# A change to a kernel

A Trainium2 kernel in Tile. Each change is traced through the code before it is run; then its result is given, and at the end why.

## The inputs

From the reference program:

~~~python
D_MODEL = 1024
BATCH = 1
SEQ = 512
DEPTH = 1
D_MIX = D_MODEL
D_SSM = D_MIX // 2
SSM_GROUP = 16
N_SSM_GROUPS = D_SSM // SSM_GROUP
SSM_STATE = 64
D_ATTN = D_MIX - D_SSM
HEAD_DIM = 64
N_HEADS = D_ATTN // HEAD_DIM
N_KV_HEADS = 2
KV_REP = N_HEADS // N_KV_HEADS
D_KV = N_KV_HEADS * HEAD_DIM
D_IN = D_SSM + D_ATTN + 2 * D_KV
WINDOW = 128
BLOCK = WINDOW
ROPE_THETA = 500000.0
ROPE_DIM = HEAD_DIM // 4
D_FF = ((8 * D_MODEL // 3 + 255) // 256) * 256
RES_HALF = 0.5
EPS = 1e-6
NEG_INF = -1e30
DT_MIN = 1e-3
DT_MAX = 1e-1
kernel_name = "hymba_s5_swa_sink_macaron"
F32 = jnp.float32
~~~

The reference program's inputs, by name, type and shape:

~~~text
x: float32 [1, 512, 1024]
ffn1_norm: float32 [1, 1024]
ffn1_w_gate: float32 [1, 1024, 2816]
ffn1_w_up: float32 [1, 1024, 2816]
ffn1_w_down: float32 [1, 2816, 1024]
mix_norm: float32 [1, 1024]
w_in: float32 [1, 1024, 1280]
ssm_A_re: float32 [1, 32, 64]
ssm_A_im: float32 [1, 32, 64]
ssm_log_dt: float32 [1, 32]
ssm_B_re: float32 [1, 32, 64, 16]
ssm_B_im: float32 [1, 32, 64, 16]
ssm_C_re: float32 [1, 32, 16, 64]
ssm_C_im: float32 [1, 32, 16, 64]
ssm_D: float32 [1, 512]
ssm_w_glu: float32 [1, 512, 512]
ssm_b_glu: float32 [1, 512]
attn_sinks: float32 [1, 8]
ssm_out_norm: float32 [1, 512]
attn_out_norm: float32 [1, 512]
w_out: float32 [1, 1024, 1024]
ffn2_norm: float32 [1, 1024]
ffn2_w_gate: float32 [1, 1024, 2816]
ffn2_w_up: float32 [1, 1024, 2816]
ffn2_w_down: float32 [1, 2816, 1024]
final_norm: float32 [1024]
~~~

## The kernel

This version passes the check below. Parts that the changes do not touch are left out, as marked.

~~~python
from contextlib import ExitStack
import numpy as np
import concourse.bacc as bacc
import concourse.bass as bass
import concourse.tile as tile
from concourse import mybir
from concourse.bass_utils import run_bass_kernel_spmd
F32 = mybir.dt.float32
F32R = mybir.dt.float32r
I32 = mybir.dt.int32
AF = mybir.ActivationFunctionType
ALU = mybir.AluOpType
AX = mybir.AxisListType
P = 128
D = 1024
L = 512
KT = D // P
DFF = 2816
NF = DFF // P
NG = 32
NP = NG // 2
SC = 16
T = 8
NCH = L // T
NH = 8
HD = 64
HALF = 8
EPS = 1e-6
FGROUPS = {1: ((0, 6), (6, 12), (12, 17), (17, 22)), 2: ((0, 6), (6, 12), (12, 18), (18, 22))}
HEADS = [0, 1, 4, 5, 2, 3, 6, 7]
# ... lines 31 to 36 stand in the diff
         "S4 S0 Q3 E4 S5 S1 S2 E0 E1 S3 E2 T0 Z1 E5 E3 S6 E6 T1 G0 G1 T2 T5 G2 V0 G3 N0 T3 S7 E7 T4 V1 T6 O0 "
         "D0 V2 T7 D1 D2 D3 V3 W0 M0 O1 W1 O2 W2 M1 O3 W3 X0 W4 N1 w2 W5 w0 X1 X2 X3 X4 W6 x0 w1 x1 w4 w3 w5 "
         "X5 X6 x2 w6 W7 x3 X7 x4 w7 x5 x6 x7")
ENGINES = ("higlu1=G hiout00=G loglu1=G loout00=G lowq3=G pt01=V pt11=V pt20=A pt21=V pt30=A pt31=V pt41=V "
         "pt51=V ql1=G ql3=G ro00=G ro02=G ro10=G ro11=V rope83=G s0000=G s0001=G s0010=G s0100=G s0101=G "
         "s1011=G s1111=G y001=A y011=A yh000=V yh100=V yh101=V yh111=V yl000=G yl010=G yl110=G zi0=V zr0=V "
         "zr1=V")
PIO2 = [float.fromhex("0x1.92p+0"), float.fromhex("0x1.fb4p-12"), float.fromhex("0x1.4442d18469899p-24")]
def lay_out(inp):
    g = {n: np.asarray(a, dtype=a.dtype) for n, a in inp.items()}
    c = np.ascontiguousarray
    out = {}
    out["xT"] = c(g["x"].reshape(L, D).T.reshape(KT, P, L))
    def wtiles(w):
        k, m = w.shape
        return w.reshape(k // P, P, m // P, P).transpose(2, 1, 0, 3)
    for i in (1, 2):
        gt = wtiles(g[f"ffn{i}_w_gate"][0])
# ... lines 55 to 60 stand in the diff
    out["gfin"] = c(np.tile(g["final_norm"][None, :], (P, 1)))
    w_in = g["w_in"][0]
    out["wu"] = c(wtiles(w_in[:, :512]))
    wq = w_in[:, 512:1024].reshape(D, 2, 4, HD).transpose(0, 2, 1, 3).reshape(D, 512)
    out["wq"] = c(wq.reshape(4, 2, P, 512).transpose(0, 2, 1, 3))
    out["wkv"] = c(w_in[:, 1024:].reshape(2, 4, P, 256).transpose(0, 2, 1, 3))
    out["wglu"] = c(wtiles(g["ssm_w_glu"][0]).reshape(2, 2, P, 4, P).transpose(0, 2, 1, 3, 4).reshape(2, P, 8, P))
    wo = wtiles(g["w_out"][0]).reshape(4, 2, P, 2, 4, P)
    out["wout"] = c(wo.transpose(3, 0, 2, 1, 4, 5).reshape(2, 4, P, 8, P))
    def cols(v):
        return v.reshape(-1, P).T
# ... lines 72 to 79 left out
    def pairs(a):
        return a.reshape(NP, 2 * 64, SC).transpose(1, 0, 2).reshape(P, NP * SC)
# ... lines 82 to 84 left out
    out["sC"] = c(np.stack([np.concatenate([cre, cim]).reshape(P, 512),
                            np.concatenate([cim, cre]).reshape(P, 512)], axis=1))
    cbd = np.zeros((2, 2, 64, NP, 2, SC), np.float32)
# ... lines 88 to 90 left out
    out["sCbd"] = c(cbd.reshape(2, P, 512).transpose(1, 0, 2))
    dp = np.zeros((P, NG, SC), np.float32)
    dd = g["ssm_D"][0].reshape(NG, SC)
    for ch in range(SC):
        dp[112 + ch, :, ch] = dd[:, ch]
    out["sD"] = c(dp.reshape(P, 512))
    inv = np.float32(500000.0) ** (-np.arange(HALF, dtype=np.float32) * np.float32(2.0) / np.float32(16.0))
    ang = np.arange(L, dtype=np.float32)[:, None] * inv.astype(np.float32)[None, :]
    cs, sn = np.cos(ang.astype(np.float64)), np.sin(ang.astype(np.float64))
    tab = np.concatenate([cs, cs, -sn, sn], axis=1).astype(np.float32)
    tab = tab.reshape(4, P, 32).transpose(1, 0, 2).reshape(P, 128)
# ... lines 102 to 106 left out
    out["cst"] = c(np.concatenate([np.eye(P), np.ones((P, P)), tab, mask, sgn], axis=1).astype(np.float32))
    return out
class Body:
    def __init__(self, ctx, tc, d, out):
        self.tc, self.nc, self.d, self.out = tc, tc.nc, d, out
        self.small = []
        self.engines = dict(kv.split("=") for kv in ENGINES.split())
# ... lines 114 to 120 stand in the diff
        nc = self.nc
        return {"V": nc.vector, "G": nc.gpsimd, "A": nc.scalar}[self.engines.get(key, default)]
    def copy(self, key, out, x, default="A"):
        e = self.eng(key, default)
        (e.copy if e is self.nc.scalar else e.tensor_copy)(out, x)
    def m2(self, dt=F32, name="m2"):
        return self.m2p.tile([P, 512], dt, name=name, tag="m2")
    def ps(self, name="ps"):
        return self.pp.tile([P, 512], F32, name=name, tag="ps")
    def tiny(self, n, name, dt=F32):
        return self.tp.tile([P, n], dt, name=name)
    def weight_tiles(self):
        return (self.wp.tile([P, 1024], F32, name="wraw"), self.wp.tile([P, 1024], F32R, name="whi"),
                self.wp.tile([P, 1024], F32R, name="wlo"))
    def weight_part(self, tiles, src, c0, c1, key=""):
        raw, hi, lo = (t[:, c0:c1] for t in tiles)
        self.nc.sync.dma_start(raw, src[:, c0:c1])
        self.copy("hi" + key, hi, raw)
        self.eng("lo" + key).tensor_tensor(lo, raw, hi.bitcast(F32), op=ALU.subtract)
    def weight(self, src, cols, key=""):
        t = self.weight_tiles()
        self.weight_part(t, src, 0, cols, key)
        return t[1][:, :cols], t[2][:, :cols]
    def mm3(self, out, wh, wl, xh, xl, start, stop):
        mm = self.nc.tensor.matmul
        mm(out, wh, xh, start=start, stop=False)
        mm(out, wh, xl, start=False, stop=False)
        mm(out, wl, xh, start=False, stop=stop)
        if self.small:
            self.small.pop(0)()
    def drain(self):
        while self.small:
            self.small.pop(0)()
    def split_gain(self, x, g):
        nc = self.nc
        hi = self.m2(F32R, "hi")
        nc.scalar.activation(hi, x, AF.Copy, scale=g)
        lo = self.m2(F32R, "lo")
        nc.vector.scalar_tensor_tensor(lo, x, g, hi.bitcast(F32), op0=ALU.mult, op1=ALU.subtract)
        return hi, lo
    def split(self, x):
        nc = self.nc
        hi = self.m2(F32R, "hi")
        nc.scalar.copy(hi, x)
        lo = self.m2(F32R, "lo")
        nc.vector.tensor_tensor(lo, x, hi.bitcast(F32), op=ALU.subtract)
        return hi, lo
    def rsqrt(self, v, n):
# ... lines 169 to 171 left out
        for i in range(3):
# ... lines 173 to 176 left out
            z = self.tiny(n, "rs_y") if i < 2 else self.tp.tile([P, n], F32, name="rs_o", bufs=4)
# ... lines 178 to 180 left out
    def rstd_tok(self, pieces, dim, done):
        nc = self.nc
        pr = self.ps("pr")
        def mm(tt, i):
            nc.tensor.matmul(pr[:, tt:tt + 1], pieces[i][:, tt * P:(tt + 1) * P], self.ones[:, 0:1],
                             start=(i == 0), stop=(i == len(pieces) - 1))
        def last():
            v = self.tiny(4, "rs_v")
            nc.vector.tensor_scalar(v, pr[:, 0:4], 1.0 / dim, EPS, op0=ALU.mult, op1=ALU.add)
            done(self.rsqrt(v, 4))
        for tt in range(4):
            for i in range(len(pieces)):
                self.small.append(lambda tt=tt, i=i: mm(tt, i))
        self.small.append(last)
    def rstd_bcast(self, rtok):
        nc = self.nc
        hi, lo = self.tiny(4, "rb_h", F32R), self.tiny(4, "rb_l", F32R)
        nc.vector.tensor_copy(hi, rtok)
        nc.vector.tensor_tensor(lo, rtok, hi.bitcast(F32), op=ALU.subtract)
        pr = self.ps("prb")
        for n, r in enumerate((hi, lo)):
# ... lines 202 to 206 left out
            nc.tensor.matmul(pr, self.ones_r, dg, start=(n == 0), stop=(n == 1))
        r = self.m2(name="R")
        nc.scalar.copy(r, pr)
# ... lines 210 to 214 left out
        def add(self, x, last=False):
            b = self.b
            sq = b.m2(name="sq")
            b.nc.scalar.activation(sq, x, AF.Square)
            if self.acc is None:
                self.acc = sq
            else:
                b.nc.gpsimd.tensor_tensor(self.acc, self.acc, sq, op=ALU.add)
            if last:
                self.pieces = [self.acc]
    def consts(self):
        nc = self.nc
        self.cst = self.cp.tile([P, 641], F32, name="cst")
        self.gains = self.cp.tile([P, 52], F32, name="gains")
# ... lines 229 to 235 left out
        self.g_ffn1, self.g_mix, self.g_ffn2, self.g_fin = (gs[:, i * 8:i * 8 + 8] for i in range(4))
        self.g_ssm, self.g_attn, self.b_glu = (gs[:, 32 + i * 4:36 + i * 4] for i in range(3))
        self.sinks = gs[:, 44:52]
    def start(self):
        nc = self.nc
        self.prenorm(self.g_ffn1)
        self.x = [self.cp.tile([P, 512], F32, name=f"x{k}") for k in range(KT)]
        src = self.d["wgu1"][0]
        ws = [self.weight_tiles() for _ in range(2)]
        cuts = {0: (0, 2), 2: (2, 5), 5: (5, 8)}
        for k in range(KT):
            nc.sync.dma_start(self.x[k], self.d["xT"][k])
            if k in cuts:
                for gu in range(2):
                    self.weight_part(ws[gu], src[gu].rearrange("p k m -> p (k m)"), cuts[k][0] * P, cuts[k][1] * P)
            self.xg.append(self.split_gain(self.x[k], self.g_ffn1[:, k:k + 1]))
        self.first = [(w[1], w[2]) for w in ws]
    def first_norm(self):
        self.nc.sync.dma_start(self.cst, self.d["cst"])
        self.ones_r = self.cp.tile([P, P], F32R, name="ones_r")
        self.nc.vector.tensor_copy(self.ones_r, self.ones)
        for k in range(KT):
            self.ss.add(self.x[k], last=(k == KT - 1))
        self.norm_tok()
    def warm_up(self):
# ... lines 261 to 263 left out
        nc.scalar.activation(self.tiny(1, "warm"), z[:, 0:1], AF.Silu)
        ps = self.ps("warm")
        for _ in range(8):
            nc.tensor.matmul(ps, z[:, 0:P], z, start=True, stop=True)
    def prenorm(self, g):
        self.xg = []
        self.ss = self.SumSq(self)
        self.next_gain = g
    def prenorm_tile(self, m):
        g = self.next_gain
        if g is not None:
            self.xg.append(self.split_gain(self.x[m], g[:, m:m + 1]))
        self.ss.add(self.x[m], last=(m == KT - 1))
    def norm_tok(self):
        self.rstd_tok(self.ss.pieces, D, lambda r: setattr(self, "rtok", r))
    def norm_bcast(self):
        self.drain()
        self.R = self.rstd_bcast(self.rtok)
    def activate(self, pg, pu):
        nc = self.nc
        g = self.m2(name="g")
        nc.vector.tensor_tensor(g, pg, self.R, op=ALU.mult)
        s = self.m2(name="s")
        nc.scalar.activation(s, g, AF.Silu)
        u = self.m2(name="u")
        nc.vector.tensor_tensor(u, pu, self.R, op=ALU.mult)
        a = self.m2(name="a")
        nc.vector.tensor_tensor(a, s, u, op=ALU.mult)
        return self.split(a)
    def first_pair(self, i, wgu, xg):
        if i == 1:
            ws = self.first
            cuts = [(k, k + 1) for k in range(KT)]
        else:
            ws = [self.weight(wgu[0, gu].rearrange("p k m -> p (k m)"), 1024) for gu in range(2)]
            cuts = [(0, KT - 1), (KT - 1, KT)]
        pair = [self.ps("gu") for _ in range(2)]
        for k0, k1 in cuts:
            if i == 2 and k1 == KT:
                self.norm_tok()
            for (wh, wl), ps in zip(ws, pair):
                for k in range(k0, k1):
                    self.mm3(ps, wh[:, k * P:(k + 1) * P], wl[:, k * P:(k + 1) * P], xg[k][0], xg[k][1],
                             k == 0, k == KT - 1)
        return pair
    def ffn(self, i, next_gain, extra):
        nc = self.nc
        xg = self.xg
        wgu, wd = self.d[f"wgu{i}"], self.d[f"wd{i}"]
        def background():
# ... lines 314 to 320 stand in the diff
            pend = []
            for f in range(f0, f1):
                if f == 0:
                    pend.append(self.first_pair(i, wgu, xg))
                    continue
                pair = []
                for gu in range(2):
                    wh, wl = self.weight(wgu[f, gu].rearrange("p k m -> p (k m)"), 1024)
                    ps = self.ps("gu")
                    for k in range(KT):
                        self.mm3(ps, wh[:, k * P:(k + 1) * P], wl[:, k * P:(k + 1) * P], xg[k][0], xg[k][1],
                                 k == 0, k == KT - 1)
                    pair.append(ps)
                    hook = hooks.get((f, gu))
                    if hook:
                        hook()
                    else:
                        background()
                pend.append(pair)
                while pend and f >= ready:
# ... lines 341 to 348 stand in the diff
                wh, wl = self.weight(wd[m, :, f0:f1].rearrange("p k m -> p (k m)"), nf * P)
                ps = self.ps("dn")
                for j in range(nf):
                    self.mm3(ps, wh[:, j * P:(j + 1) * P], wl[:, j * P:(j + 1) * P], acts[j][0], acts[j][1],
                             j == 0, j == nf - 1)
                nc.vector.scalar_tensor_tensor(self.x[m], ps, 0.5, self.x[m], op0=ALU.mult, op1=ALU.add)
                if last:
                    self.prenorm_tile(m)
                else:
# ... lines 358 to 363 stand in the diff
        steps = []
        def step(f):
            steps.append(f)
            return f
        S = self
        def tt(out, a, b, op, eng=None):
            (eng or V).tensor_tensor(out, a, b, op=op)
# ... lines 371 to 386 left out
        def rint(out, a, scale):
            t = self.tiny(NG, "s_rint")
            ts(t, a, scale, ALU.mult, RND, ALU.add)
            ts(out, t, RND, ALU.subtract)
        def poly(out, r, cs, first):
            p = self.tiny(NG, "s_pl")
            ts(p, r, cs[0], ALU.mult)
            for cc in cs[1:]:
# ... lines 395 to 398 left out
        def exp(out, x):
# ... lines 400 to 412 left out
            tt(k2, k, k1, ALU.subtract)
# ... lines 414 to 419 left out
        prm = cp.tile([P, 3 * NG], F32, name="s_prm")
        are, aim, ldt = (prm[:, i * NG:(i + 1) * NG] for i in range(3))
        ar, ai, er, cs_, sn_, zr, zi = (cp.tile([P, NG], F32, name=f"s_{n}")
                                        for n in ("ar", "ai", "er", "c", "s", "zr", "zi"))
        @step
        def _():
# ... lines 426 to 434 left out
        def _():
# ... lines 436 to 444 left out
            for i, (v, c) in enumerate(((k, -c1), (K, -4096 * c2), (k, -c2), (K, -4096 * c3), (k, -c3))):
# ... lines 446 to 448 left out
            q = t32("q4")
# ... lines 450 to 466 left out
            tt(cs_, a, b, ALU.subtract)
# ... lines 468 to 474 left out
        def _():
# ... lines 476 to 482 left out
            for o, s1, s2, op in ((zr, nr, ai, ALU.add), (zi, ai, nr, ALU.subtract)):
# ... lines 484 to 488 left out
        pr = {n: cp.tile([P, NP], F32, name=f"p_{n}") for n in ("ar", "ai", "er", "c", "s", "zr", "zi")}
        @step
        def _():
            for n, src in (("ar", ar), ("ai", ai), ("er", er), ("c", cs_), ("s", sn_), ("zr", zr), ("zi", zi)):
                v = src.rearrange("p (q g) -> p q g", g=2)
                for g2 in range(2):
                    V.tensor_copy(pr[n][g2 * 64:g2 * 64 + 64], v[g2 * 64:g2 * 64 + 64, :, g2])
        def big(name):
            return cp.tile([P, 4096], F32, name=name, tag="big", bufs=2)
        S.big = big
        aB = big("aB").rearrange("p (r q s c) -> p r q s c", r=2, q=NP, s=T)
        def bc(v, n):
            k = v.shape[1]
            return v.rearrange("p (q o) -> p q o", o=1).broadcast_to([P, k, n])
        def half(t, i):
            return t[:, i * 256:(i + 1) * 256].rearrange("p (q c) -> p q c", q=NP)
        @step
        def _():
            sb = S.m2(name="sB")
            nc.sync.dma_start(sb, d["sB"])
            bre, bim = half(sb, 0), half(sb, 1)
            zrb, zib = bc(pr["zr"], SC), bc(pr["zi"], SC)
            t = S.m2(name="tB")
            t2 = S.m2(name="tB2")
            tt(half(t, 0), bre, zrb, ALU.mult, G)
            tt(half(t, 1), bim, zib, ALU.mult, G)
            tt(aB[:, 0, :, 7], half(t, 0), half(t, 1), ALU.subtract, G)
            tt(half(t2, 0), bim, zrb, ALU.mult, G)
            tt(half(t2, 1), bre, zib, ALU.mult, G)
            tt(aB[:, 1, :, 7], half(t2, 0), half(t2, 1), ALU.add, G)
        def chain_b(s):
            def f():
                arb, aib = bc(pr["ar"], SC), bc(pr["ai"], SC)
                x, y = aB[:, 0, :, s + 1], aB[:, 1, :, s + 1]
                t = S.m2(name="tB")
                t2 = S.m2(name="tB2")
                tt(half(t, 0), x, arb, ALU.mult, G)
                tt(half(t, 1), y, aib, ALU.mult, G)
                tt(aB[:, 0, :, s], half(t, 0), half(t, 1), ALU.subtract, G)
                tt(half(t2, 0), y, arb, ALU.mult, G)
                tt(half(t2, 1), x, aib, ALU.mult, G)
                tt(aB[:, 1, :, s], half(t2, 0), half(t2, 1), ALU.add, G)
            return f
        for s in range(T - 2, -1, -1):
            steps.append(chain_b(s))
        mv = big("matV")
        S.matV = [mv[:, r * 2048:(r + 1) * 2048] for r in range(2)]
        def matv(r, q4):
            def f():
                ps = S.ps("tV")
                for i in range(4):
                    q = q4 * 4 + i
                    nc.tensor.transpose(ps[:, i * P:(i + 1) * P], aB[:, r, q].rearrange("p s c -> p (s c)"), S.ident)
                (nc.scalar.copy if q4 % 2 else V.tensor_copy)(S.matV[r][:, q4 * 512:(q4 + 1) * 512], ps)
            return f
        for r in range(2):
            for q4 in range(4):
                steps.append(matv(r, q4))
# ... lines 547 to 549 left out
        def _():
# ... lines 551 to 556 left out
            st["ps"] = S.ps("qp")
            st["dd"] = dd
            def mm(q, r, c):
                nc.tensor.matmul(st["ps"][:, q * 32:(q + 1) * 32], aB[:, r, q].rearrange("p s c -> p (s c)"),
                                 c[:, q * 32:(q + 1) * 32], start=(r == 0), stop=(r == 1))
            for q in range(NP):
                for r, c in ((0, cr), (1, nci)):
                    S.small.append(lambda q=q, r=r, c=c: mm(q, r, c))
            S.small.append(toep)
        def toep():
            ps, dd = st["ps"], st["dd"]
            qs = S.m2(name="qs")
            tt(qs, ps, dd, ALU.add)
            z = S.m2(name="zero")
            V.memset(z, 0.0)
            nc.sync.dma_start(dz[:, :, T:].rearrange("c g b e -> c g (b e)"),
                              z[0:SC, 0:112].rearrange("p (o x) -> p o x", o=1).broadcast_to([SC, NG, 112]))
# ... lines 574 to 582 stand in the diff
            tt(s2, s, s, ALU.mult)
            tt(cs2, c, s, ALU.mult)
            cn, sn = self.tiny(NP, "q_cn"), self.tiny(NP, "q_sn")
            tt(cn, c2, s2, ALU.subtract)
            ts(sn, cs2, 2.0, ALU.mult)
            a, b, f = self.tiny(NP, "q_a"), self.tiny(NP, "q_b"), self.tiny(NP, "q_f")
            tt(a, cn, cn, ALU.mult)
            tt(b, sn, sn, ALU.mult)
            m = self.tiny(NP, "q_m")
            tt(m, a, b, ALU.add)
            ts(f, m, -0.5, ALU.mult, 1.5, ALU.add)
            co, so = self.tiny(NP, "q_co"), self.tiny(NP, "q_so")
# ... lines 595 to 598 left out
        def _():
            e2, e4, e8 = (self.tiny(NP, f"e{n}") for n in (2, 4, 8))
            tt(e2, pr["er"], pr["er"], ALU.mult)
            tt(e4, e2, e2, ALU.mult)
            tt(e8, e4, e4, ALU.mult)
            G.tensor_copy(S.rho, bc(e8, NCH))
            G.memset(S.rho[:, :, 0:1], 0.0)
            c, s = pr["c"], pr["s"]
            for _ in range(3):
                c, s = square(c, s)
            st["c"], st["s"] = c, s
            G.memset(S.ec[:, :, 0:1], 1.0)
            G.memset(S.es[:, :, 0:1], 0.0)
        def double(n):
            def f():
                c, s = st["c"], st["s"]
                cb, sb = bc(c, n), bc(s, n)
                e, i = S.ec[:, :, 0:n], S.es[:, :, 0:n]
                v = [S.m2(name=f"tE{j}")[:, :NP * n].rearrange("p (q n) -> p q n", q=NP) for j in range(4)]
                tt(v[0], e, cb, ALU.mult, G)
                tt(v[1], i, sb, ALU.mult, G)
                tt(S.ec[:, :, n:2 * n], v[0], v[1], ALU.subtract, G)
                tt(v[2], e, sb, ALU.mult, G)
                tt(v[3], i, cb, ALU.mult, G)
                tt(S.es[:, :, n:2 * n], v[2], v[3], ALU.add, G)
                if 2 * n < NCH:
# ... lines 625 to 627 left out
        while n < NCH:
            steps.append(double(n))
            n *= 2
        @step
        def _():
            S.drain()
            S.matC = big("matC").rearrange("p (g s c) -> p g s c", g=NG, s=T)
            pq = [S.m2(name="sC") for _ in range(2)]
# ... lines 636 to 642 left out
        def chain_c(j):
            def f():
# ... lines 645 to 651 left out
                if j < T:
# ... lines 653 to 656 left out
                    tt(yn, t[0], t[1], ALU.subtract, G)
# ... lines 658 to 660 left out
        for j in range(1, T + 1):
            steps.append(chain_c(j))
        return steps
    def load_matT(self, _):
        self.matT = self.big("matT").rearrange("p (g x) -> p g x", g=NG)
# ... lines 666 to 668 left out
    def mixing(self):
        nc, d = self.nc, self.d
        V, A, G, PE = nc.vector, nc.scalar, nc.gpsimd, nc.tensor
        xg = self.xg
        self.du = self.dp.tile([512, 512], F32, name="du")
        self.U = {}
        self.S = {}
        pu, pq, qs, ks, hold = {}, [], {}, {}, {}
        self.v = self.m2(name="v").rearrange("p (t c) -> p t c", t=4)
        self.kH = [self.m2(F32R, "kH") for _ in range(2)]
        self.kL = [self.m2(F32R, "kL") for _ in range(2)]
# ... lines 680 to 684 left out
        self.attn = [(self.m2(F32R, "ah"), self.m2(F32R, "al")) for _ in range(4)]
# ... lines 686 to 689 left out
        def u_mm(m):
            wh, wl = self.weight(d["wu"][m].rearrange("p k m -> p (k m)"), 1024, f"u{m}")
            pu[m] = self.ps("pu")
            for k in range(KT):
                self.mm3(pu[m], wh[:, k * P:(k + 1) * P], wl[:, k * P:(k + 1) * P], xg[k][0], xg[k][1],
                         k == 0, k == KT - 1)
        def norm(i):
            (self.norm_bcast if i else self.norm_tok)()
        def tok_mm(wname, c, n, nk):
            key = (wname, c)
            if c == 0:
                hold[wname] = [self.ps("pt") for _ in range(4)]
            wh, wl = self.weight(d[wname][c].rearrange("p k m -> p (k m)"), 1024, f"{wname}{c}")
            for kk in range(nk):
                k = c * nk + kk
                for t in range(4):
                    xs = [xg[k][i][:, t * P:(t + 1) * P] for i in range(2)]
                    wsl = slice(kk * n, (kk + 1) * n)
                    o = hold[wname][t][:, 0:n]
                    PE.matmul(o, xs[0], wh[:, wsl], start=(k == 0), stop=False)
                    PE.matmul(o, xs[0], wl[:, wsl], start=False, stop=False)
                    PE.matmul(o, xs[1], wh[:, wsl], start=False, stop=(k == KT - 1))
        def k_out(_):
            for t in range(4):
                r = self.rtok[:, t:t + 1]
                ps = hold["wkv"][t]
                kt = self.tp.tile([P, 2, HD], F32, name="kt", bufs=4)
                A.activation(kt.rearrange("p h e -> p (h e)"), ps[:, 0:P], AF.Copy, scale=r)
                if self.eng(f"v{t}", "A") is A:
                    A.activation(self.v[:, t], ps[:, P:2 * P], AF.Copy, scale=r)
# ... lines 720 to 722 left out
                ks[t] = kt
        def k_t(_):
            ps = self.ps("tk")
            for t in range(4):
                PE.transpose(ps[:, t * P:(t + 1) * P], ks[t].rearrange("p h e -> p (h e)"), self.ident)
            for kv in range(2):
                rows, other = (slice(r * 64, r * 64 + 64) for r in (kv, 1 - kv))
                hi = self.kH[kv].bitcast(F32)
                A.copy(self.kH[kv][rows], ps[rows])
                A.copy(self.kH[kv][other], ps[rows])
                V.tensor_tensor(self.kL[kv][rows], ps[rows], hi[rows], op=ALU.subtract)
        def q_out(t):
# ... lines 735 to 738 left out
            A.activation(q.rearrange("p h e -> p (h e)"), hold["wq"][t], AF.Copy, scale=hold["rq"][:, t:t + 1])
            self.apply_rope(q, t, NH)
            qs[t] = q
        def q_t(t):
# ... lines 743 to 747 left out
            e, src = self.eng(f"ql{t}"), ps
            if e is G:
                src = self.m2(name="qraw")
# ... lines 751 to 756 left out
        def out_half(half, m):
# ... lines 758 to 762 left out
            for k in range(4):
                c = ((m % 2) * 4 + k) * P
                src = (self.s2, self.attn)[half][k]
# ... lines 766 to 769 left out
            self.eng(f"w{m}", "G").tensor_tensor(self.x[m], t, self.x[m], op=ALU.add)
# ... lines 771 to 796 left out
    def apply_rope(self, t, tt, nh):
        V = self.eng(f"rope{nh}{tt}")
# ... lines 799 to 806 left out
    def ssm_state(self, h):
        nc = self.nc
        V, G, PE = nc.vector, nc.gpsimd, nc.tensor
# ... lines 810 to 818 left out
        ec, es, rho = (t[:, h * 8:(h + 1) * 8].rearrange("p q n -> p (q n)") for t in (self.ec, self.es, self.rho))
        t = [self.m2(name=f"ri{i}") for i in range(4)]
        V.tensor_tensor(t[0], pv[0], ec, op=ALU.mult)
        V.tensor_tensor(t[1], pv[1], es, op=ALU.mult)
        V.tensor_tensor(t[2], pv[1], ec, op=ALU.mult)
        V.tensor_tensor(t[3], pv[0], es, op=ALU.mult)
        zr, zi = self.m2(name="zr"), self.m2(name="zi")
        self.eng(f"zr{h}", "G").tensor_tensor(zr, t[0], t[1], op=ALU.add)
        self.eng(f"zi{h}", "G").tensor_tensor(zi, t[2], t[3], op=ALU.subtract)
        wr, wi = self.m2(name="wr"), self.m2(name="wi")
        V.tensor_tensor_scan(wr, rho, zr, 0.0, op0=ALU.mult, op1=ALU.add)
        V.tensor_tensor_scan(wi, rho, zi, 0.0, op0=ALU.mult, op1=ALU.add)
# ... lines 831 to 834 left out
        self.S[h] = []
# ... lines 836 to 846 left out
    def ssm_out(self, h):
        nc = self.nc
        A, V, PE = nc.scalar, nc.vector, nc.tensor
        U = self.U[h]
        yg = self.cp.tile([P, T, 8, SC], F32, name="yg", tag="u4", bufs=2)
        for i in range(2):
            ps = self.ps("py")
# ... lines 854 to 861 left out
            A.activation(yg[:, :, i * 4:(i + 1) * 4].rearrange("p s g c -> p g s c"),
# ... lines 863 to 865 left out
    def ssm_out_t(self, h):
        nc = self.nc
        A, V, PE = nc.scalar, nc.vector, nc.tensor
        yg = self.yg[h]
        for m2 in range(2):
            m = 2 * h + m2
            self.y[m], self.ys[m] = self.m2(name="y"), (self.m2(F32R, "yh"), self.m2(F32R, "yl"))
        for j in range(2):
# ... lines 874 to 878 left out
            for m2 in range(2):
                m = 2 * h + m2
                y, hi, lo = (t[:, j * 256:(j + 1) * 256] for t in (self.y[m], *self.ys[m]))
                sv = lambda t: t.rearrange("p (s n) -> p s n", s=4)
                key = f"{h}{j}{m2}"
                self.copy("yh" + key, sv(hi), pv[:, :, m2])
                self.copy("y" + key, sv(y), pv[:, :, m2], "V")
                self.eng("yl" + key).tensor_tensor(lo, y, hi.bitcast(F32), op=ALU.subtract)
    def glu(self, m):
        nc = self.nc
        if m % 2 == 0:
            self.wg = self.weight(self.d["wglu"][m // 2].rearrange("p k m -> p (k m)"), 1024, f"glu{m // 2}")
        ps = self.ps("glu")
        for k in range(4):
            c = ((m % 2) * 4 + k) * P
            self.mm3(ps, self.wg[0][:, c:c + P], self.wg[1][:, c:c + P], self.ys[k][0], self.ys[k][1], k == 0, k == 3)
        sg = self.m2(name="sg")
        nc.scalar.activation(sg, ps, AF.Sigmoid, bias=self.b_glu[:, m:m + 1])
# ... lines 897 to 899 left out
        self.ss_ssm.add(y2, last=(m == 3))
        self.y2.append(y2)
# ... lines 902 to 916 left out
    def scores(self, i):
        b, half = divmod(i, 2)
        nc = self.nc
        V, PE = nc.vector, nc.tensor
# ... lines 921 to 923 left out
        tiny = lambda n: self.tp.tile([P, 4], F32, name=n, bufs=6)
        mx = tiny("mx")
        sc = []
        for pr in range(2):
            ps = self.ps("sc")
            for j in range(2):
                h = HEADS[half * 4 + pr * 2 + j]
# ... lines 931 to 936 left out
            for j in range(2):
                c = pr * 2 + j
                V.tensor_tensor_reduce(s[:, j * 256:j * 256 + W], ps[:, j * 256:j * 256 + W], mask, 1.0, -3.0e38,
                                       op0=ALU.add, op1=ALU.max, accum_out=mx[:, c:c + 1])
            sc.append(s)
        sink = self.sinks[:, half * 4:half * 4 + 4]
        m, ng, ds = tiny("m"), tiny("ng"), tiny("ds")
        V.tensor_tensor(m, mx, sink, op=ALU.max)
        V.tensor_scalar(ng, m, -1.0, None, op0=ALU.mult)
        V.tensor_tensor(ds, sink, m, op=ALU.subtract)
        self.sc[i] = (sc, ng, ds)
    def softmax(self, i):
        b, half = divmod(i, 2)
        nc = self.nc
        V, A = nc.vector, nc.scalar
        W = P if b == 0 else 2 * P
        sc, ng, ds = self.sc[i]
        tiny = lambda n: self.tp.tile([P, 4], F32, name=n, bufs=6)
        sums, es, den = tiny("sums"), tiny("es"), tiny("den")
        prs = []
        for pr, s in enumerate(sc):
            p = self.m2(name="pr")
            for j in range(2):
                c = pr * 2 + j
                A.activation(p[:, j * 256:j * 256 + W], s[:, j * 256:j * 256 + W], AF.Exp, bias=ng[:, c:c + 1],
                             accum_out=sums[:, c:c + 1])
            prs.append(p)
        A.activation(es, ds, AF.Exp)
        V.tensor_tensor(den, sums, es, op=ALU.add)
        if half == 0:
            self.rec[b] = self.tp.tile([P, NH], F32, name="rec", bufs=4)
        V.reciprocal(self.rec[b][:, half * 4:half * 4 + 4], den)
        self.probs[i] = prs
    def probs_t(self, i):
        b, half = divmod(i, 2)
# ... lines 972 to 975 left out
        for pr, p in enumerate(self.probs[i]):
# ... lines 977 to 982 left out
            self.copy(f"pt{i}{pr}", pt[:, :2 * W], ps[:, :2 * W], "VA"[pr])
            pts.append(pt)
        self.pts[i] = pts
    def values(self, b):
        nc = self.nc
        V, A, PE = nc.vector, nc.scalar, nc.tensor
# ... lines 989 to 991 left out
        for n, h in enumerate(HEADS):
# ... lines 993 to 1001 left out
        A.activation(self.m2(name="sq"), ya, AF.Square, accum_out=self.ssq[:, b:b + 1])
        self.ya[b] = ya
    def attn_out(self, b):
        nc = self.nc
        yn = self.ya[b]
        ps = self.ps("ty")
        for k in range(4):
            nc.tensor.transpose(ps[:, k * P:(k + 1) * P], yn[:, k * P:(k + 1) * P], self.ident)
        for n in range(4):
            k = HEADS[2 * n] // 2
            g = self.g_attn[:, k:k + 1]
            hi, lo = (a[:, b * P:(b + 1) * P] for a in self.attn[k])
# ... lines 1014 to 1035 stand in the diff
        po, xt = {}, {}
        for tb in range(2):
            for c in range(2):
                direct = (tb, c) == (1, 1)
                ps = self.ps("po")
                for k in range(4):
                    xk = self.x[c * 4 + k][:, 256 + tb * P:256 + (tb + 1) * P]
                    o = ps[:, k * P:(k + 1) * P]
                    if direct:
# ... lines 1045 to 1047 left out
                if direct:
                    po[tb, c] = ps
                else:
                    xt[tb, c] = self.m2(name="xt")
                    nc.scalar.copy(xt[tb, c], ps)
        dn = {}
        def down(m, js):
# ... lines 1055 to 1062 stand in the diff
            down(m, range(nf - 1))
        acc = None
        xs = []
        for m in range(KT):
            down(m, range(nf - 1 if m < early else 0, nf))
            x = self.x[m][:, 0:256]
            nc.vector.tensor_tensor(x, dn[m], x, op=ALU.add)
            sq = self.m2(name="sq")[:, 0:256]
            nc.scalar.activation(sq, x, AF.Square)
            xs.append(self.m2(name="xs")[:, 0:256])
            nc.scalar.activation(xs[m], x, AF.Copy, scale=self.g_fin[:, m:m + 1])
            if m == 0:
                acc = sq
            elif m < KT - 1:
                nc.vector.tensor_tensor(acc, acc, sq, op=ALU.add)
        def rstd_t():
            v = self.tiny(2, "rs_v2")
            for tt in range(2):
                pr = self.ps("pr")
                for n, s in enumerate((acc, sq)):
                    ins = nc.tensor.matmul(pr[:, 0:1], s[:, tt * P:(tt + 1) * P], self.ones[:, 0:1],
                                           start=(n == 0), stop=(n == 1))
                nc.vector.tensor_scalar(v[:, tt:tt + 1], pr[:, 0:1], 1.0 / D, EPS, op0=ALU.mult, op1=ALU.add)
            self.rt = self.rsqrt(v, 2)
            return ins
        def bcast_t():
# ... lines 1089 to 1094 left out
            nc.scalar.copy(rb, prb)
            for m in range(KT):
                o = self.m2(name="o")[:, 0:256]
                nc.gpsimd.tensor_tensor(o, xs[m], rb, op=ALU.mult)
                nc.sync.dma_start(self.out[0][m], o)
            return ins
        def rsqrt_scaled(v):
            y = self.tiny(1, "rt_y")
            nc.vector.tensor_scalar(y.bitcast(I32), v.bitcast(I32), -0.5, 1597463007.0, op0=ALU.mult, op1=ALU.add)
            for c in (3.0, 12.0, 768.0):
# ... lines 1105 to 1107 left out
                nc.vector.scalar_tensor_tensor(z, w, c, y, op0=ALU.subtract, op1=ALU.mult)
# ... lines 1109 to 1112 left out
        for tb in range(2):
            t = slice(256 + tb * P, 256 + (tb + 1) * P)
            s = [self.tiny(1, f"rt_s{c}") for c in range(2)]
            for c in range(2):
                direct = (tb, c) in po
                ps = po[tb, c] if direct else self.ps("po")
                cs = slice(c * 512, (c + 1) * 512)
                for j in range(nf):
                    hi, lo = acts[j][0][:, t], acts[j][1][:, t]
                    mm = nc.tensor.matmul
# ... lines 1123 to 1131 stand in the diff
                    nc.vector.tensor_tensor(xn, ps, xt[tb, c], op=ALU.add)
                    ps = xn
                nc.scalar.activation(self.m2(name="sq"), ps, AF.Square, accum_out=s[c])
                if c == 0:
                    v0 = self.tiny(1, "rt_v0")
                    nc.vector.tensor_scalar(v0, s[0], 1.0 / D, EPS, op0=ALU.mult, op1=ALU.add)
                    xg = self.m2(name="xg")
                    nc.vector.tensor_tensor(xg, ps, gb[:, cs], op=ALU.mult)
            v = self.tiny(1, "rt_v")
            nc.vector.scalar_tensor_tensor(v, s[1], 1.0 / D, v0, op0=ALU.mult, op1=ALU.add)
            r = rsqrt_scaled(v)
            o = [self.m2(name="o") for _ in range(2)]
            nc.scalar.activation(o[0], xg, AF.Copy, scale=r)
# ... lines 1145 to 1147 left out
def kernel(**inputs):
    arrs = lay_out(inputs)
    nc = bacc.Bacc("TRN2", target_bir_lowering=False, num_devices=1)
    d = {n: nc.dram_tensor(n, a.shape, F32, kind="ExternalInput").ap() for n, a in arrs.items()}
    out = [nc.dram_tensor("out0", (KT, P, 256), F32, kind="ExternalOutput").ap(),
           nc.dram_tensor("out1", (2, P, D), F32, kind="ExternalOutput").ap()]
    with tile.TileContext(nc, schedule_with_timeline_sim=True) as tc, ExitStack() as ctx:
        b = Body(ctx, tc, d, out)
        b.warm_up()
        b.consts()
# ... lines 1158 to 1164 stand in the diff
~~~

## The check

Each version is built for the chip and then run in the instruction-level simulator with its race detector on. The run must end, and the outputs must be finite and agree with the reference within bounds. A version can fail by a data race, a semaphore race, a deadlock, NaN or inf, wrong values, a read of memory that it has not written, or a refusal by the build. The simulator fills memory that was never written with NaN and refuses most reads of bytes that still belong to an earlier tile. Tile gives a tile its slot at its first write; tiles of one tag take their slots in the order in which the code first writes them, while other ready work may be reordered; a deadlock over slots is found when the kernel is built.

## Change 1, to the kernel above

~~~diff
--- before.py
+++ after.py
@@ -31,6 +31,7 @@
 TAIL_EARLY = 0
 PR_AT = (0, 0, 1)
 PRB_AT = (0, 1, 3)
+NCL = 4
 SCALED = -1.0 / 8192.0
 RND = 12582912.0
 ORDER = ("R0 K0 U1 K1 U0 R1 u0 U2 U3 u1 k0 l0 C0 u2 u3 P0 l1 t0 C1 P1 C2 L0 C3 q0 q3 Y0 q2 q1 Q2 Y1 Z0 Q0 Q1 "
@@ -55,6 +56,10 @@
         up = wtiles(g[f"ffn{i}_w_up"][0])
         out[f"wgu{i}"] = c(np.stack([gt, up], axis=1))
         out[f"wd{i}"] = c(wtiles(g[f"ffn{i}_w_down"][0]))
+    gu = out.pop("wgu2")
+    out["wgu2"] = c(gu[:NCL])
+    pr = gu[NCL:].reshape((NF - NCL) // 2, 2, 2, P, 2, 4 * P)
+    out["wgs2"] = c(pr.transpose(0, 2, 1, 3, 4, 5).reshape((NF - NCL) // 2, 2, 2, P, 8 * P))
     f0 = FGROUPS[2][-1][0]
     out["wdt"] = c(g["ffn2_w_down"][0, f0 * P:].reshape(NF - f0, P, D))
     out["wd2"] = c(out["wd2"][:, :, :f0])
@@ -114,7 +119,7 @@
         self.cp = ctx.enter_context(tc.tile_pool(name="cp", bufs=1))
         self.wp = ctx.enter_context(tc.tile_pool(name="wp", bufs=3))
         self.tp = ctx.enter_context(tc.tile_pool(name="tp", bufs=2))
-        self.m2p = ctx.enter_context(tc.tile_pool(name="m2p", bufs=45))
+        self.m2p = ctx.enter_context(tc.tile_pool(name="m2p", bufs=43))
         self.pp = ctx.enter_context(tc.tile_pool(name="pp", bufs=8, space=bass.MemoryType.PSUM))
         self.dp = ctx.enter_context(tc.tile_pool(name="dp", bufs=1, space=bass.MemoryType.DRAM))
     def eng(self, key, default="V"):
@@ -314,7 +319,7 @@
             if extra:
                 extra.pop(0)()
         groups = FGROUPS[i]
-        hooks = {1: {(1, 1): self.first_norm, (2, 1): self.norm_bcast}, 2: {(1, 1): self.norm_bcast}}[i]
+        hooks = {(1, 1): self.first_norm, (2, 1): self.norm_bcast}
         ready = max(hooks)[0]
         for gi, (f0, f1) in enumerate(groups):
             acts = []
@@ -341,8 +346,6 @@
                     acts.append(self.activate(*pend.pop(0)))
             last = gi == len(groups) - 1
             if last:
-                if i == 2:
-                    return self.tail(f0, acts)
                 self.prenorm(next_gain)
             nf = f1 - f0
             for m in range(KT):
@@ -358,6 +361,159 @@
                     background()
         while extra:
             extra.pop(0)()
+    def down(self, wd, f0, f1, acts, after):
+        nf = f1 - f0
+        for m in range(KT):
+            wh, wl = self.weight(wd[m, :, f0:f1].rearrange("p k m -> p (k m)"), nf * P)
+            ps = self.ps("dn")
+            for j in range(nf):
+                self.mm3(ps, wh[:, j * P:(j + 1) * P], wl[:, j * P:(j + 1) * P], acts[j][0], acts[j][1],
+                         j == 0, j == nf - 1)
+            self.nc.vector.scalar_tensor_tensor(self.x[m], ps, 0.5, self.x[m], op0=ALU.mult, op1=ALU.add)
+            after()
+    def quarters(self):
+        nc, cp = self.nc, self.cp
+        V, A, G = nc.vector, nc.scalar, nc.gpsimd
+        h = []
+        def scaled():
+            for k in range(KT):
+                t = self.m2(name="h")
+                V.scalar_tensor_tensor(t, self.x[k], self.g_ffn2[:, k:k + 1], self.R, op0=ALU.mult, op1=ALU.mult)
+                h.append((t[:, 0:256], t[:, 256:512]))
+        big = [cp.tile([P, 4, 1024], F32R, name="xq", tag="big", bufs=2) for _ in range(2)]
+        homes = [b[:, i] for b in big for i in range(4)]
+        homes += [cp.tile([P, 1024], F32R, name="xr", tag="rce", bufs=3) for _ in range(3)]
+        homes += [cp.tile([P, 1024], F32R, name="xu", tag="u4", bufs=2) for _ in range(2)]
+        homes += [cp.tile([P, 1024], F32R, name="xx")]
+        names = ("b11", "b21", "b22", "t1", "n2", "t3", "t4")
+        self.xq = {n: [t.rearrange("p (k c) -> p k c", k=4) for t in homes[2 * i:2 * i + 2]]
+                   for i, n in enumerate(names)}
+        def split(n, ks, x, sign):
+            hi, lo = (t[:, ks] for t in self.xq[n])
+            if sign > 0:
+                A.copy(hi, x)
+                V.tensor_tensor(lo, x, hi.bitcast(F32), op=ALU.subtract)
+            else:
+                A.mul(hi, x, -1.0)
+                V.scalar_tensor_tensor(lo, x, -1.0, hi.bitcast(F32), op0=ALU.mult, op1=ALU.subtract)
+        def sums(ks):
+            e, d, t2, t4 = (self.m2(name=n).rearrange("p (k c) -> p k c", k=2) for n in ("qe", "qd", "q2", "q4"))
+            for i, k in enumerate(ks):
+                (b11, b12), (b21, b22) = h[k], h[k + 4]
+                G.tensor_tensor(e[:, i], b12, b11, op=ALU.subtract)
+                G.tensor_tensor(t2[:, i], b22, e[:, i], op=ALU.subtract)
+                G.tensor_tensor(d[:, i], b22, b12, op=ALU.subtract)
+                G.tensor_tensor(t4[:, i], t2[:, i], b21, op=ALU.subtract)
+            sl = slice(ks[0], ks[0] + 2)
+            return [("n2", sl, t2, -1), ("t1", sl, e, -1), ("t3", sl, d, 1), ("t4", sl, t4, 1)]
+        todo = []
+        def plain(n, row, col):
+            for k in range(4):
+                split(n, k, h[4 * row + k][col], 1)
+        def combos(i):
+            for t in todo[i]:
+                split(*t)
+        return [scaled, lambda: todo.append(sums((0, 1))), lambda: todo.append(sums((2, 3))),
+                lambda: plain("b11", 0, 0), lambda: plain("b21", 1, 0), lambda: combos(0), lambda: combos(1),
+                lambda: plain("b22", 1, 1)]
+    def pair_weights(self, j, gu):
+        nc = self.nc
+        src = self.d["wgs2"][j, gu]
+        raw = [self.wp.tile([P, 1024], F32, name="wraw") for _ in range(2)]
+        for f in range(2):
+            nc.sync.dma_start(raw[f], src[f])
+        a = [[r[:, i * 512:(i + 1) * 512] for i in range(2)] for r in raw]
+        s = [self.m2(name=f"s{n}") for n in range(4)]
+        add = lambda o, x, y: nc.gpsimd.tensor_tensor(o, x, y, op=ALU.add)
+        add(s[0], a[1][0], a[1][1])
+        add(s[1], s[0], a[0][0])
+        add(s[2], a[0][0], a[1][0])
+        add(s[3], s[1], a[0][1])
+        return [a[0][0], a[0][1], s[1], s[0], s[2], s[3], a[1][1]]
+    def pair(self, j):
+        nc = self.nc
+        V, A = nc.vector, nc.scalar
+        ws = [self.pair_weights(j, gu) for gu in range(2)]
+        xs = ("b11", "b21", "n2", "t1", "t3", "b22", "t4")
+        bank = ("a", "b", "a", "c", "a", "c", "a")
+        new = (1, 1, 0, 1, 0, 0, 0)
+        ps = [{}, {}]
+        ab = [(self.m2(name="fa"), self.m2(name="fb")) for _ in range(2)]
+        for n in range(7):
+            for gu in range(2):
+                wh, wl = self.split(ws[gu][n])
+                if new[n]:
+                    ps[gu][bank[n]] = self.ps("gu" + bank[n])
+                o = ps[gu][bank[n]][:, 0:256]
+                xh, xl = self.xq[xs[n]]
+                for k in range(4):
+                    self.mm3(o, wh[:, k * P:(k + 1) * P], wl[:, k * P:(k + 1) * P], xh[:, k], xl[:, k],
+                             bool(new[n]) and k == 0, k == 3)
+                fa, fb = ab[gu]
+                a, b, c = (ps[gu][x][:, 0:256] if x in ps[gu] else None for x in "abc")
+                c11, c12, c21, c22 = fa[:, 0:256], fa[:, 256:512], fb[:, 0:256], fb[:, 256:512]
+                if n == 0:
+                    A.copy(c11, a)
+                elif n == 1:
+                    V.tensor_tensor(c11, b, c11, op=ALU.add)
+                elif n == 2:
+                    A.copy(c12, a)
+                elif n == 3:
+                    A.copy(c22, c)
+                elif n == 4:
+                    V.tensor_tensor(c22, a, c22, op=ALU.add)
+                elif n == 5:
+                    V.tensor_tensor(c12, c, c12, op=ALU.add)
+                    if gu == 0:
+                        A.activation(fa, fa, AF.Silu)
+                    else:
+                        V.tensor_tensor(fa, fa, ab[0][0], op=ALU.mult)
+                elif gu == 0:
+                    A.activation(c21, a, AF.Silu, scale=-1.0)
+                    A.activation(c22, c22, AF.Silu, scale=-1.0)
+                else:
+                    ga = ab[0][1]
+                    V.scalar_tensor_tensor(c22, c22, -1.0, ga[:, 256:512], op0=ALU.mult, op1=ALU.mult)
+                    V.scalar_tensor_tensor(c21, a, -1.0, ga[:, 0:256], op0=ALU.mult, op1=ALU.mult)
+        return [self.split(t) for t in ab[1]]
+    def ffn2(self):
+        xg, wgu, wd = self.xg, self.d["wgu2"], self.d["wd2"]
+        prep, acts, pend = [], [], []
+        for gi, (f0, f1) in enumerate(FGROUPS[2]):
+            acts = []
+            f = f0
+            while f < f1:
+                if f >= NCL:
+                    acts += self.pair((f - NCL) // 2)
+                    f += 2
+                    if gi == len(FGROUPS[2]) - 1 and f == f1 - 2:
+                        self.tail_weights(0)
+                    continue
+                if f == 0:
+                    pend.append(self.first_pair(2, wgu, xg))
+                else:
+                    got = []
+                    for gu in range(2):
+                        wh, wl = self.weight(wgu[f, gu].rearrange("p k m -> p (k m)"), 1024)
+                        ps = self.ps("gu")
+                        for k in range(KT):
+                            self.mm3(ps, wh[:, k * P:(k + 1) * P], wl[:, k * P:(k + 1) * P], xg[k][0], xg[k][1],
+                                     k == 0, k == KT - 1)
+                        got.append(ps)
+                        if (f, gu) == (1, 0):
+                            self.norm_bcast()
+                            prep = self.quarters()
+                        for _ in range(2):
+                            if prep:
+                                prep.pop(0)()
+                    pend.append(got)
+                    while pend:
+                        acts.append(self.activate(*pend.pop(0)))
+                f += 1
+            if gi == len(FGROUPS[2]) - 1:
+                self.tail_weights(1)
+                return self.tail(f0, acts)
+            self.down(wd, f0, f1, acts, lambda: None)
     def prep_steps(self):
         nc, cp, tp, d = self.nc, self.cp, self.tp, self.d
         V, G = nc.vector, nc.gpsimd
@@ -574,9 +730,7 @@
             for s in range(T):
                 nc.sync.dma_start(dz[:, :, s], qs[s * SC:(s + 1) * SC].rearrange("p (g e) -> p g e", g=NG))
         S.dz = dz
-        S.rho = cp.tile([P, NP, NCH], F32, name="rho")
-        S.ec = cp.tile([P, NP, NCH], F32, name="ec")
-        S.es = cp.tile([P, NP, NCH], F32, name="es")
+        S.rho, S.ec, S.es = (cp.tile([P, NP, NCH], F32, name=n, tag="rce", bufs=3) for n in ("rho", "ec", "es"))
         def square(c, s):
             c2, s2, cs2 = (self.tiny(NP, f"q_{n}") for n in ("c2", "s2", "cs"))
             tt(c2, c, c, ALU.mult)
@@ -1014,22 +1168,37 @@
             nc.scalar.activation(hi, ps[:, n * P:(n + 1) * P], AF.Copy, scale=g)
             nc.vector.scalar_tensor_tensor(lo, ps[:, n * P:(n + 1) * P], g, hi.bitcast(F32),
                                            op0=ALU.mult, op1=ALU.subtract)
-    def tail(self, f0, acts):
-        nc = self.nc
-        nf = NF - f0
+    def tail_weights(self, half):
+        nc = self.nc
         wd = self.d["wdt"]
-        his, los = [], []
-        for j in range(nf):
-            raw = self.wp.tile([P, D], F32, name="wraw")
-            nc.sync.dma_start(raw, wd[j])
-            if j % 4 == 0:
-                bh = self.cp.tile([P, 4 * D], F32R, name="tailhi", tag="big", bufs=2)
-                bl = self.cp.tile([P, 4 * D], F32R, name="taillo", tag="big", bufs=2)
-            hi, lo = (b[:, (j % 4) * D:(j % 4 + 1) * D] for b in (bh, bl))
+        nf = wd.shape[0]
+        cs = slice(half * 512, (half + 1) * 512)
+        if half == 0:
+            self.tail_w = [[None, None] for _ in range(nf)], [[None, None] for _ in range(nf)]
+            self.tail_raw = []
+            for j in range(0, nf, 2):
+                raw = self.wp.tile([P, 2, 512], F32, name="wraw")
+                nc.sync.dma_start(raw, wd[j:j + 2, :, cs].rearrange("j p c -> p j c"))
+                self.tail_raw.append(raw)
+            homes = [[self.wp.tile([P, 2, 512], F32R, name=n) for n in ("whi", "wlo")] for j in range(0, nf, 2)]
+        else:
+            for j in range(0, nf, 2):
+                raw = self.wp.tile([P, 2, 512], F32, name="wraw")
+                nc.sync.dma_start(raw, wd[j:j + 2, :, cs].rearrange("j p c -> p j c"))
+                self.tail_raw.append(raw)
+            b = self.cp.tile([P, 2, 2, 2, 512], F32R, name="tailw", tag="big", bufs=2)
+            homes = [[b[:, n, i] for n in range(2)] for i in range(nf // 2)]
+        for i, (hi, lo) in enumerate(homes):
+            raw = self.tail_raw.pop(0)
             nc.scalar.activation(hi, raw, AF.Copy, scale=0.5)
             nc.vector.scalar_tensor_tensor(lo, raw, 0.5, hi.bitcast(F32), op0=ALU.mult, op1=ALU.subtract)
-            his.append(hi)
-            los.append(lo)
+            for jj in range(2):
+                self.tail_w[0][2 * i + jj][half] = hi[:, jj]
+                self.tail_w[1][2 * i + jj][half] = lo[:, jj]
+    def tail(self, f0, acts):
+        nc = self.nc
+        nf = NF - f0
+        his, los = self.tail_w
         gb = self.cp.tile([P, D], F32, name="gb", tag="u4", bufs=2)
         nc.sync.dma_start(gb, self.d["gfin"])
         nc.vector.tensor_scalar(gb, gb, SCALED, None, op0=ALU.mult)
@@ -1055,8 +1224,8 @@
             if m not in dn:
                 dn[m] = self.ps("dn")[:, 0:256]
             for j in js:
-                c = slice(m * P, (m + 1) * P)
-                self.mm3(dn[m], his[j][:, c], los[j][:, c], acts[j][0][:, 0:256], acts[j][1][:, 0:256],
+                hf, c = m // 4, slice(m % 4 * P, (m % 4 + 1) * P)
+                self.mm3(dn[m], his[j][hf][:, c], los[j][hf][:, c], acts[j][0][:, 0:256], acts[j][1][:, 0:256],
                          j == 0, j == nf - 1)
         early = TAIL_EARLY
         for m in range(early):
@@ -1123,9 +1292,9 @@
                     with ExitStack() as st:
                         if behind is not None:
                             st.enter_context(self.tc.issue_after(behind.ins))
-                        mm(ps, hi, his[j][:, cs], start=(j == 0 and not direct), stop=False)
-                    mm(ps, hi, los[j][:, cs], start=False, stop=False)
-                    mm(ps, lo, his[j][:, cs], start=False, stop=(j == nf - 1))
+                        mm(ps, hi, his[j][c], start=(j == 0 and not direct), stop=False)
+                    mm(ps, hi, los[j][c], start=False, stop=False)
+                    mm(ps, lo, his[j][c], start=False, stop=(j == nf - 1))
                     behind = step[tb, c, j]() if (tb, c, j) in step else behind
                 if not direct:
                     xn = self.m2(name="xn")
@@ -1158,7 +1327,7 @@
         b.start()
         b.ffn(1, b.g_mix, b.prep_steps())
         b.mixing()
-        b.ffn(2, None, [])
+        b.ffn2()
     r = run_bass_kernel_spmd(nc, [arrs], core_ids=[0])
     a, b = (r.results[0][n] for n in ("out0", "out1"))
     return np.concatenate([a.reshape(D, 256).T, b.reshape(256, D)])[None]
~~~

### Trace

1. The hunks, in order.
- `NCL = 4`: a new constant.
- `lay_out`: `wgu2` keeps f 0..3; f 4..21 become `wgs2`, shape (9, 2, 2, 128, 1024).
- `m2p`: `bufs` 45 to 43.
- `ffn`: one `hooks` table; the `i == 2` exit to `tail` is removed.
- New `down`, `quarters`, `pair_weights`, `pair`, `ffn2`: tags `m2`, `big`, `rce`, `u4`, `xx`, `wraw`, `whi`, `wlo`, PSUM tag `ps`.
- `rho`, `ec`, `es` move to tag `rce`, 3 slots.
- `tail_weights(half)`: half 0 in `whi`/`wlo`, half 1 in one `big` tile.
- `tail` indexes `his[j][hf]` and `his[j][c]`.
- `kernel` calls `b.ffn2()`.

2. Layout. `gu` is (22, 2, 128, 8, 128). `gu[4:]` is reshaped to (pair, f, gu, P, k-half, 512) and transposed to (pair, gu, f, P, 1024). So `src[f]` is one f tile and `a[f][i]` its k-half i. The groups call pair 0 at f=4, pairs 1..3 at f=6, 8, 10, pairs 4..6 at f=12, 14, 16, pairs 7 and 8 at f=18, 20. All nine indices are in range.

3. Space. Two `m2` slots fewer give back 2 × 2048 = 4096 bytes a partition; `xx` is 1024 × 4 = 4096 bytes. `rho`, `ec`, `es` are 16 × 64 × 4 = 4096 bytes each, as is `xr`. `xu` matches `yg` at 4096; `xq` and `tailw` are 16384, the size of `big`. The net growth is zero. `homes` has 8 + 3 + 2 + 1 = 14 entries for 7 names × 2.

4. Do the all-plus sums in `pair_weights` give the right product? Write aij for `a[i][j]`. s0 = a10+a11, s1 = s0+a00, s2 = a00+a10, s3 = s1+a01. With e = b12−b11: `t1` = −e, `n2` = −(b22−e), `t3` = b22−b12, `t4` = b22−e−b21.
- n=0, 1: c11 = a00·b11 + a01·b21, correct.
- n=2: bank a = a00·b11 − s1·(b22−e), copied to c12.
- n=3: bank c = −s0·e; n=5 adds s3·b22. c12 = a00·b11 − s1·b22 + s1·e − s0·e + s3·b22 = a00·b11 + a00·e + a01·b22 = a00·b12 + a01·b22, correct.
- n=4: bank a adds s2·(b22−b12). Collecting terms, a = −a10·b11 − a11·(b22−e). c22 = a − s0·e = −a10·b12 − a11·b22.
- n=6: a adds a11·(b22−e−b21), leaving −a10·b11 − a11·b21.
Row two comes out negated, and `scale=-1.0` on the gate and `-1.0` on the up branch undo it. `R` is already inside `h`, so nothing is scaled twice. The arithmetic holds.

5. PSUM in `pair`. Banks a, b, c for two `gu` take at most 6 of 8 slots. Each has `start=True` once, on its own tile. At n=2, 4, 5, 6 the matmuls add with `start=False` after a `stop=True`. The Trainium skill, PSUM — Partial Sum Buffer, says the written-bits stay set until the next first matmul on that bank, and that a synchronised read of a partial sum is allowed. Only columns 0:256 are written and read. Each vector instruction has at most one PSUM input, and GpSimd touches only `raw`, `s`, `h` and the sum tiles, all in SBUF.

6. Order in `ffn2` for f 0..3. `first_pair(2, ...)` queues `norm_tok`; at (1,0) `norm_bcast` drains it and sets `R` before `scaled` reads it. The eight `prep` entries run two at a time: (1,0) `scaled`, sums(0,1); (1,1) sums(2,3), `b11`; (2,0) `b21`, combos 0; (2,1) combos 1, `b22`. Every `xq` entry is written before f=4. The peak of `m2` here is 16 `xg` + `R` + 8 `h` + 8 sums + 4 acts + about 4 temporaries = 41 of 43; tiles left over from `mixing` are in lines left out.

7. Do the `wraw` slots suffice in `pair`? `wp` has `bufs=3`. The first line is `ws = [self.pair_weights(j, gu) for gu in range(2)]`, and each call makes `raw = [self.wp.tile([P, 1024], F32, name="wraw") for _ in range(2)]`. Run pair 0 at f=4, with the earlier raws released:
- gu=0: `raw[0]` takes slot 1, `raw[1]` slot 2; the four adds write s0..s3.
- gu=1: `raw[0]` takes slot 3; the DMA into `raw[1]` is the fourth and needs a release.
The returned list holds views of the raws: `a[0][0]`, `a[0][1]`, `a[1][1]`. The readers left on each holder:
- gu=0 `raw[0]`: `self.split(ws[0][0])` at n=0 and `self.split(ws[0][1])` at n=1.
- gu=0 `raw[1]`: the split at n=6.
- gu=1 `raw[0]`: its adds, and the splits at n=0 and n=1.
So each of the three releases depends on a `split`.

8. Can those splits run before the fourth DMA? `split` begins `hi = self.m2(F32R, "hi")` and `nc.scalar.copy(hi, x)`, a first write of a tile with `tag="m2"`. In the code, the `m2` first writes just before it are gu=1's `s = [self.m2(name=f"s{n}") ...]`. The first of these is `add(s[0], a[1][0], a[1][1])`, which reads gu=1's `raw[1]`. Tiles of one tag are first written in the order the code writes them, so `hi` at n=0 comes after that `s[0]`. The chain closes: the DMA into gu=1 `raw[1]` needs a `wraw` slot; the slot needs a split at n=1 or later; the split's `hi` follows gu=1 `s[0]`; `s[0]` needs the DMA. Free `m2` slots do not help, since at f=4 only 8 acts and 4 sums hold any, and the block is one of order. `ab` is first written after the n=0 matmuls and opens no other path. This is a slot cycle on every schedule, already in pair 0.

9. The remaining places. `tail_weights(0)`, called after pair 7, uses 2 `wraw`, 2 `whi`, 2 `wlo`, within 3 each, and `pair` uses neither `whi` nor `wlo`. `tail_weights(1)` takes a `big` slot and `gb` a `u4` slot; both come free after pair 8's matmuls, which precede them in the code. `homes[i]` = `b[:, 0, i]`, `b[:, 1, i]`, each (128, 2, 512). In `down`, m=5 gives hf=1 and columns 128:256 of the half, which is column 640:768 of `wdt`; `his[j][c]` equals the old `[:, cs]`. `ffn` is now called for i=1 only, with the same hooks as before, so the removed branch takes no wait with it.

10. Weighing. Layout, signs, PSUM use, space and the tail indices close. The `m2` peak in step 6 is near its limit but under it on the printed lines. The cycle of steps 7 and 8 follows from printed lines alone: four `wraw` tiles on three slots, with every release behind an `m2` write that itself needs the fourth. It should be met first, as a deadlock reported when the kernel is built.

Verdict before the run: it deadlocks (chance of passing: 10 in 100).

### Result

The version deadlocked.

~~~text
DeadlockException: Deadlock detected!
Tile wraw_5702 (needed by I-5704, InstDMACopy from kernel.py::424) is waiting for a slot of tag 'wraw' (without tag= or offset=, a tile's tag is its name) of pool 'wp' (bufs=3); all of that tag's slots are held by wraw_5689, wraw_5690, wraw_5701.
Tile gb_8890 (needed by I-8891, InstDMACopy from kernel.py::1203) is waiting for a slot of tag 'u4' of pool 'cp' (bufs=2); all of that tag's slots are held by xu_5403, xu_5404.
If the tiles on a line above must be live at the same time, raise bufs= for their tag or give some of them another tag.
  line 1323, in kernel: with tile.TileContext(nc, schedule_with_timeline_sim=True) as tc, ExitStack() as ctx:
~~~

## Trying a fix

Steps 7 and 8 found it: `wraw_5702` is the DMA into gu=1 `raw[1]` of pair 0, and `wraw_5689`, `wraw_5690`, `wraw_5701` are the three raws holding `bufs=3`. The fourth raw needs storage outside `wraw`; `pair` leaves tag `whi` unused. The `gb_8890` line, behind `xu_5403` and `xu_5404`, follows.

~~~diff
--- before.py
+++ after.py
@@ -420,5 +420,5 @@
         nc = self.nc
         src = self.d["wgs2"][j, gu]
-        raw = [self.wp.tile([P, 1024], F32, name="wraw") for _ in range(2)]
+        raw = [self.wp.tile([P, 1024], F32, name="whi" if gu * f else "wraw") for f in range(2)]
         for f in range(2):
             nc.sync.dma_start(raw[f], src[f])
~~~

Each pair now holds three `wraw` and one `whi`. The tight place is pair 8: `tail_weights(0)` already holds two of three `whi`, leaving exactly one for it. Both tags have 4096-byte slots, so space does not grow. Taken in code order every printed tile then finds a slot. What remains uncertain is what the deadlock hid: accumulation after `stop=True`, the numerical bounds of the seven-product form, and `m2` tiles on left-out lines. Chance of passing: 76 in 100.

The patched version stopped with an error in the simulator.

~~~text
RuntimeError: I-5793: start=False matmul into gua_5721 outside an open accumulation group in that PSUM bank (none started, already stopped, or the data belongs to another group): missing start=True?
~~~

### A second try, on top of the first

The first fault is gone: the build ends and the simulator reaches the matmuls of `pair`. A second fault, hidden before, shows: `gua_5721` is a bank-a tile. With `new = (1, 1, 0, 1, 0, 0, 0)`, n=0 starts and, by `k == 3`, stops its group; `A.copy(c11, a)` reads it, and n=2 then passes `start=False`, so I-5793 is likely its first matmul. The same slip sits at n=4 and n=6 in bank a and n=5 in bank c, 4 products for each `gu`. Step 5's reliance on surviving written-bits does not satisfy the simulator's group rule. Withholding `stop` would make the copies read open groups, so each product gets its own start and stop, and the running sums move to `fa` and `fb` in SBUF. The seven products stay.

~~~diff
--- before.py
+++ after.py
@@ -449,5 +449,5 @@
                 for k in range(4):
                     self.mm3(o, wh[:, k * P:(k + 1) * P], wl[:, k * P:(k + 1) * P], xh[:, k], xl[:, k],
-                             bool(new[n]) and k == 0, k == 3)
+                             k == 0, k == 3)
                 fa, fb = ab[gu]
                 a, b, c = (ps[gu][x][:, 0:256] if x in ps[gu] else None for x in "abc")
@@ -455,12 +455,15 @@
                 if n == 0:
                     A.copy(c11, a)
+                    A.copy(c12, a)
                 elif n == 1:
                     V.tensor_tensor(c11, b, c11, op=ALU.add)
                 elif n == 2:
-                    A.copy(c12, a)
+                    V.tensor_tensor(c12, a, c12, op=ALU.add)
                 elif n == 3:
-                    A.copy(c22, c)
+                    A.copy(c21, c12)
+                    V.tensor_tensor(c12, c, c12, op=ALU.add)
                 elif n == 4:
-                    V.tensor_tensor(c22, a, c22, op=ALU.add)
+                    V.tensor_tensor(c22, a, c12, op=ALU.add)
+                    V.tensor_tensor(c21, a, c21, op=ALU.add)
                 elif n == 5:
                     V.tensor_tensor(c12, c, c12, op=ALU.add)
@@ -470,10 +473,12 @@
                         V.tensor_tensor(fa, fa, ab[0][0], op=ALU.mult)
                 elif gu == 0:
-                    A.activation(c21, a, AF.Silu, scale=-1.0)
+                    V.tensor_tensor(c21, a, c21, op=ALU.add)
+                    A.activation(c21, c21, AF.Silu, scale=-1.0)
                     A.activation(c22, c22, AF.Silu, scale=-1.0)
                 else:
                     ga = ab[0][1]
+                    V.tensor_tensor(c21, a, c21, op=ALU.add)
                     V.scalar_tensor_tensor(c22, c22, -1.0, ga[:, 256:512], op0=ALU.mult, op1=ALU.mult)
-                    V.scalar_tensor_tensor(c21, a, -1.0, ga[:, 0:256], op0=ALU.mult, op1=ALU.mult)
+                    V.scalar_tensor_tensor(c21, c21, -1.0, ga[:, 0:256], op0=ALU.mult, op1=ALU.mult)
         return [self.split(t) for t in ab[1]]
     def ffn2(self):
~~~

Writing Mn for product n, the sums become c11 = M0+M1, c12 = M0+M2+M3+M5, c22 = M0+M2+M3+M4 and c21 = M0+M2+M4+M6, the values of step 4. Every group in `pair` is started, stopped and only then read, and no tile or slot is added. Each vector add still has one PSUM input. The risk left is a further hidden fault in the tail, or the numerical bounds. Chance of passing: 83 in 100.

The patched version passed the check.

The run confirms the second cause and, with the first, that both faults are gone; it was not run on a chip. The two patches together cure both for the check. The second gives up accumulation across products in banks a and c for extra adds, more than the chip's rule in step 5 asks for. Withholding `stop` was not run, so nothing shows whether the simulator refuses a read of an open group; on the chip a synchronised read of one is allowed. "The fourth raw needs storage outside `wraw`" is too strong: a split written ahead of that load could also free a slot.

## Why change 1 failed

The rule that decides the deadlock is Tile's, given with the check: tiles of one tag are first written in code order. Before the change, `weight_part` protected these lines: a raw's only readers were its own copy and subtract into `whi` and `wlo`, so no later load stood ahead of its release.

The second fault has another rule, in the simulator's message: a matmul with `start=False`, issued as `mm3` issues it here, needs an accumulation group open in its bank. The Trainium skill, in PSUM — Partial Sum Buffer, says that on hardware the last-matmul flag has no observable effect and the written-bits stay set. By that rule the sums of step 5 hold on the chip, and only the checker objects to them. For the gate and up products the old code kept one group in each bank, started at `k == 0`, stopped at `k == KT - 1` and read after that.

On a chip. The build stops while the instructions are being ordered, so no program exists and nothing reaches a chip.

The trace in hindsight. Steps 7 and 8 decided the first run, and they hold.

Step 5 closed `start=False` after `stop=True` on the chip's rule alone, and step 10 counted PSUM use as closed. For this check it was not: once the slot cycle was gone, the simulator refused the first such matmul that it reached. The trace named no second fault.

Step 6's 41 of 43 used a guessed 4 temporaries and did not count tiles left over from `mixing`, as it said. The patched version keeps `bufs=43` and `quarters` and passes, so the slots suffice there, whatever the exact peak.

To carry over. When a change loads several tiles of one tag before any is consumed, count them against `bufs`. If they exceed it, check whether every holder has a reader that cannot run before the waiting load, either through data or because its output is first written after a tile of the same tag that needs that load. Where a bank is added to after a stop, check the simulator's group rule as well as the chip's.
